# A change to a kernel

A Trainium2 kernel in Tile for eight cores. Each change is traced through the code before it is run; then its result is given, and at the end why.

## The inputs

From the reference program:

~~~python
D_MODEL = 1024
BATCH = 1
SEQ = 512
DEPTH = 1
CONV_DIM = 1024
CONV_WIDTH = 3
DIFF_HEADS = 8
DIFF_HEAD_DIM = 64
DIFF_V_DIM = 2 * DIFF_HEAD_DIM
Q_BLOCK = 128
N_BUCKETS = 32
MAX_DISTANCE = 128
MEM_LEN = 256
CROSS_HEADS = 4
CROSS_HEAD_DIM = D_MODEL // CROSS_HEADS
PEER_HEADS = 8
N_KEYS = 128
N_EXPERTS = N_KEYS * N_KEYS
PEER_TOPK = 16
PEER_DK = 256
PEER_DK_HALF = PEER_DK // 2
PEER_CHUNK = 128
IN_SPLITS = [CONV_DIM, CONV_DIM, CONV_DIM,
             DIFF_HEADS * 2 * DIFF_HEAD_DIM,
             DIFF_HEADS * 2 * DIFF_HEAD_DIM,
             DIFF_HEADS * DIFF_V_DIM,
             D_MODEL, D_MODEL]
IN_COLS = sum(IN_SPLITS)
kernel_name = "hybrid_conv_diffattn_peer_block"
~~~

The reference program's inputs, by name, type and shape, before any split over the cores:

~~~text
x: bfloat16 [1, 512, 1024]
mem: bfloat16 [1, 256, 1024]
norm_mix_g: bfloat16 [1, 1024]
w_in: bfloat16 [1, 1024, 8192]
conv_w: bfloat16 [1, 3, 1024]
w_conv_out: bfloat16 [1, 1024, 1024]
lambda_q1: bfloat16 [1, 64]
lambda_k1: bfloat16 [1, 64]
lambda_q2: bfloat16 [1, 64]
lambda_k2: bfloat16 [1, 64]
subln_g: bfloat16 [1, 128]
w_attn_out: bfloat16 [1, 1024, 1024]
w_mix_out: bfloat16 [1, 1024, 1024]
rel_bias: bfloat16 [32, 8]
norm_cross_g: bfloat16 [1, 1024]
norm_mem_g: bfloat16 [1, 1024]
w_cq: bfloat16 [1, 1024, 1024]
w_ckv: bfloat16 [1, 1024, 2048]
w_co: bfloat16 [1, 1024, 1024]
norm_ffn_g: bfloat16 [1, 1024]
w_pq: bfloat16 [1, 1024, 2048]
sub_keys: bfloat16 [1, 2, 8, 128, 128]
peer_u: bfloat16 [1, 16384, 1024]
peer_v: bfloat16 [1, 16384, 1024]
final_g: bfloat16 [1024]
~~~

## The kernel

This version passes the check below. Parts that the changes do not touch are left out, as marked.

~~~python
import math
import numpy as np
import concourse.bass as bass
from concourse import mybir
BF = mybir.dt.bfloat16
F16 = mybir.dt.float16
F32 = mybir.dt.float32
U16 = mybir.dt.uint16
I32 = mybir.dt.int32
AF = mybir.ActivationFunctionType
ALU = mybir.AluOpType
AX = mybir.AxisListType
ALL = ("core_a", "core_b", "hbm")
GROUPS = [list(range(8))]
def input_shard_spec():
    return {
        "peer_u": (None, ALL, None),
        "peer_v": (None, ALL, None),
        "rel_bias": (None, ALL),
    }
def _bucket_table():
    d = np.arange(-127, 256)
# ... lines 23 to 35 left out
def kernel(tc, ins, outs):
    nc = tc.nc
    pid = nc.sync.partition_id()
# ... lines 39 to 41 left out
    def act(o, i, f, **k):
        return nc.scalar.activation(o, i, f, **k)
    def tt(o, a, b, op, e=None):
        return (e or nc.vector).tensor_tensor(o, a, b, op)
    def stt(o, a, s, b, op0, op1, **k):
        return nc.vector.scalar_tensor_tensor(o, a, s, b, op0, op1, **k)
    def ts(o, a, s1, s2, op0, op1=None, e=None, **k):
        if op1 is None:
            return (e or nc.vector).tensor_scalar(o, a, s1, None, op0, **k)
        return (e or nc.vector).tensor_scalar(o, a, s1, s2, op0, op1, **k)
    mm = nc.tensor.matmul
    ident_np = nc.inline_tensor(np.eye(128, dtype=np.float32), name="c_ident")
    oh_np = nc.inline_tensor(_bucket_table(), name="c_oh")
    iota_np = nc.inline_tensor(np.tile(np.repeat(np.arange(128, dtype=np.float16), 16), (128, 1)), name="c_iota")
    slots = []
    for a in range(16):
        nb = 16 if a == 0 else 8 if a == 1 else 5 if a < 4 else 3 if a < 8 else 1
        slots += [(a, b) for b in range(nb)]
    NS = len(slots)
    slotid_np = nc.inline_tensor(np.tile(np.arange(NS, dtype=np.float32), (128, 1)), name="c_slot")
    fscr = nc.dram_tensor("fscr", [1, 384], F32)
    with tc.sbuf_pool(name="P", bufs=1) as P, tc.sbuf_pool(name="W", bufs=8) as W, tc.psum_pool(
        name="ps", bufs=1
    ) as PS:
        def pmm(shape=(128, 512), dt=F32, n="mm"):
            return PS.tile(list(shape), dt, name="mm", tag="mm", bufs=3)
        def ptp(shape, dt):
            return PS.tile(list(shape), dt, name="tp", tag="tp", bufs=2)
        def psm(shape, dt=F32):
            return PS.tile(list(shape), dt, name="sm", tag="sm", bufs=1)
        def pbig(shape, dt=F32):
            return PS.tile(list(shape), dt, name="bg", tag="bg", bufs=1)
        def w16(shape, dt=BF, n="w16"):
            return W.tile(list(shape), dt, name=n, tag="w16")
        pa_cm = tc.sbuf_pool(name="A", bufs=1)
        A = pa_cm.__enter__()
        def t2(shape, dt, n):
            return A.tile(list(shape), dt, name=n, tag="t2", bufs=6)
        ms_cm = tc.manual_schedule()
        ms_cm.__enter__()
        def gated(ins, dep):
            if dep is not None:
                tc.add_manual_dep(
                    ins.ins,
                    dep.ins.name,
                    mybir.DependencyInfo(mybir.DependencyClass.Sync, mybir.DependencyReason.DATA),
                    reason="load order",
                )
        warm = A.tile([128, 256], BF, name="warm")
        nc.vector.memset(warm[:], 0.0)
        wps = pbig((128, 256))
        for _ in range(18):
            mm(wps[:], warm[:, 0:128], warm[:], start=True, stop=True)
        identf = P.tile([128, 128], F32, name="identf")
        nc.gpsimd.dma_start(out=identf[:], in_=ident_np[:, :])
        gv0 = A.tile([8, 128], BF, name="gv0")
        nc.gpsimd.dma_start(out=gv0[:], in_=ins["norm_mix_g"][0].rearrange("(k p) -> k p", p=128))
        rb = A.tile([33, 1], BF, name="rb")
        nc.vector.memset(rb[:], 1.0)
        nc.gpsimd.dma_start(out=rb[0:32, :], in_=ins["rel_bias"][:, :])
        ohm = A.tile([33, 383], F32, name="ohm")
# ... lines 103 to 109 left out
        vecs = A.tile([48, 128], BF, name="vecs")
# ... lines 111 to 117 left out
        onesf = P.tile([128, 128], F32, name="onesf")
        nc.vector.memset(onesf[:], 1.0)
        onesb = P.tile([128, 128], BF, name="onesb")
        nc.vector.memset(onesb[:], 1.0)
        epst = P.tile([128, 3], F32, name="epst")
# ... lines 123 to 125 left out
        identb = P.tile([128, 128], BF, name="identb")
        identh = P.tile([128, 128], F16, name="identh")
        nc.vector.tensor_copy(identb[:], identf[:])
        nc.vector.tensor_copy(identh[:], identf[:])
        rbf = A.tile([33, 1], F32, name="rbf")
# ... lines 131 to 133 left out
        def load_in(*ss):
            for s in ss:
                nc.sync.dma_start(out=w_in[:, s], in_=wiv[:, s, :, bass.ds(col0, 128)])
        load_in(3, 4, 5)
        frow = A.tile([1, 383], F32, name="frow")
        hank = A.tile([128, 256], F32, name="hank")
# ... lines 140 to 142 left out
        def bias_row():
            fps = psm([1, 383])
            mm(fps[:], rbf[:], ohm[:], start=True, stop=True)
            nc.vector.tensor_copy(frow[:], fps[:])
            nc.sync.dma_start(out=fscr[:, 0:383], in_=frow[:])
            nc.sync.dma_start(out=hank[:], in_=bass.AP(fscr[:, :].tensor, 0, [[1, 128], [1, 256]]))
        def rstd_of(o, ss, n, eps):
            act(o, ss, AF.Ln, scale=1.0 / n, bias=epst[:, eps : eps + 1])
            act(o, o, AF.Exp, scale=-0.5)
        vt = P.tile([128, 48], F32, name="vt")
        gm1 = P.tile([128, 8], F32, name="gm1")
        tpv = ptp([128, 8], BF)
        nc.tensor.transpose(tpv[:], gv0[:], identb[0:8, 0:8])
        nc.vector.tensor_copy(gm1[:], tpv[:])
        def proj(s, p=None, lo=True, hi=True):
            p = p or pmm()
            for part, on in ((xhi, hi), (xlo, lo)):
# ... lines 160 to 169 left out
        ssx = A.tile([128, 4], F32, name="ssx")
        rx = A.tile([128, 4], F32, name="rx")
        R = A.tile([128, 512], F32, name="R")
        R8 = A.tile([128, 512], F32, name="R8")
        R2 = A.tile([128, 512], F32, name="R2")
        def xsq(tb):
            jq = t2([128, 1024], BF, "jq")
            act(jq[:], xn[tb][:], AF.Square, accum_out=ssx[:, tb : tb + 1])
        pq_, pk_ = pmm(), pmm()
        tps_ = {}
        def x_t(k):
            tps_[k] = tp = ptp([128, 512], BF)
            for tb in range(4):
                nc.tensor.transpose(tp[:, tb * 128 : tb * 128 + 128], xn[tb][:, k * 128 : k * 128 + 128], identb[:])
            if k:
                for _ in range(2):
                    mm(wps[:], warm[:, 0:128], warm[:], start=True, stop=True)
        def x_hl(k):
            tp = tps_[k]
            act(xhi[:, k], tp[:], AF.Copy, scale=gm1[:, k : k + 1])
            stt(xlo[:, k], tp[:], gm1[:, k : k + 1], xhi[:, k], ALU.mult, ALU.subtract)
        def qk_hi(p, s_, k):
            mm(p[:], w_in[:, s_, k], xhi[:, k], start=(k == 0), stop=False)
# ... lines 193 to 215 left out
        for s in range(2):
            nc.sync.dma_start(out=wkv[:, s], in_=wkvv[:, s, :, bass.ds(col0, 128)])
        xo = A.tile([64, 1024], BF, name="xo")
        nc.sync.dma_start(out=xo[:], in_=ins["x"][0, bass.ds(tok0, 64), :])
        keysn = P.tile([128, 16, 128], BF, name="keysn")
        def neww():
            return w16([128, 8, 1024])
        def loadw(t, name, ks=range(0, 8, 2), dep=None, c0=0):
            v = ins[name][0].rearrange("(k p) c -> p k c", p=128)
            for k in ks:
                gated(nc.sync.dma_start(out=t[:, k : k + 2], in_=v[:, k : k + 2, c0 : c0 + 1024]), dep)
# ... lines 227 to 232 left out
        uview = ins["peer_u"][0].rearrange("(i p) d -> p i d", p=128)
        uns = []
        def uload(n, dep=None):
            for _ in range(n):
                un = P.tile([128, 1024], BF, name="un", bufs=4)
                gated(nc.sync.dma_start(out=un[:], in_=uview[:, len(uns), :]), dep)
                uns.append(un)
        for tb in range(4):
            xsq(tb)
        rstd_of(rx[:], ssx[:], 1024, 0)
        proj(3, pq_, hi=False)
        proj(4, pk_, hi=False)
        rps = psm([128, 512])
        for tb in range(4):
            dg = A.tile([128, 128], F32, name="dg", bufs=4)
            ts(dg[:], identf[:], rx[:, tb : tb + 1], None, ALU.mult)
            mm(rps[:, tb * 128 : tb * 128 + 128], onesf[:], dg[:], start=True, stop=True)
        vv = A.tile([128, 4, 128], F16, name="vv")
# ... lines 251 to 257 left out
        def hilo(p, r, n):
            f = t2([128, 512], F32, n)
            hi = A.tile([128, 512], F16, name=n + "h")
            lo = A.tile([128, 512], F16, name=n + "l")
            tt(f[:], p[:], r[:], ALU.mult)
            act(hi[:], f[:], AF.Copy)
            tt(lo[:], f[:], hi[:], ALU.subtract)
            return hi, lo
# ... lines 266 to 273 left out
        subg = P.tile([128, 1], F32, name="subg")
        ts(subg[:], vt[:, 40:41], 0.8, None, ALU.mult)
        lp = P.tile([128, 2], F32, name="lp")
# ... lines 277 to 280 left out
        le = P.tile([128, 2], F32, name="le")
        act(le[:], lps[:], AF.Exp)
        nlam = P.tile([128, 1], F32, name="nlam")
        tt(nlam[:], le[:, 1:2], le[:, 0:1], ALU.subtract)
        ts(nlam[:], nlam[:], -0.2, None, ALU.add)
        DD = A.tile([128, 256], F32, name="DD")
        nc.vector.tensor_copy(DD[:], hank[:, ::-1])
        snz = P.tile([128, 8, 2, 64], F16, name="snz")
        sng = P.tile([128, 8, 2, 64], F32, name="sng")
        oT = P.tile([128, 512], F16, name="oT")
        rz_ = P.tile([128, 8, 2, 64], F16, name="rz_")
        ro = P.tile([128, 8, 64], F16, name="ro")
        rg = P.tile([128, 8, 2, 64], F32, name="rg")
        def send(cc_, sem, dst, src, pat, kind="rearrange"):
            inc = cc_.remote_dma_broadcast_einops(dst, src, remote_sem=sem, **{kind: pat})
            cc_.wait_inc(sem, inc, acquire=[dst])
        ab = {}
        def att_s(i):
            w = (i + 1) * 128
            S = pbig((128, 2, 512))
# ... lines 301 to 310 left out
            nm = A.tile([128, 2], F32, name="nm", bufs=2)
            nc.vector.tensor_reduce(nm[:], S[:, :, 0:w], AX.X, ALU.max, negate=True)
            pe = A.tile([128, 2, 512], F16, name="pe", bufs=2)
            z = A.tile([128, 2], F32, name="z", bufs=2)
            for c in range(2):
                act(pe[:, c, 0:w], S[:, c, 0:w], AF.Exp, bias=nm[:, c : c + 1], accum_out=z[:, c : c + 1])
            rz = A.tile([128, 3], F32, name="rz", bufs=2)
# ... lines 318 to 320 left out
            at = A.tile([128, 512], F16, name="at", bufs=2)
            stt(at[:, 0:w], pe[:, 1, 0:w], rz[:, 2:3], pe[:, 0, 0:w], ALU.mult, ALU.add)
            ab[i] = (at, rz)
        def att_p(i):
            at, rz = ab[i]
            tp = ptp([128, 4, 128], F16)
            for j in range(i + 1):
                nc.tensor.transpose(tp[:, j], at[:, j * 128 : j * 128 + 128], identh[:])
            aT = A.tile([128, 4, 128], F16, name="aT", bufs=2)
            act(aT[:, 0 : i + 1], tp[:, 0 : i + 1], AF.Copy)
            ab[i] = (aT, rz)
        def att_v(i):
# ... lines 333 to 336 left out
            sso = A.tile([128, 1], F32, name="sso", bufs=2)
            jk = A.tile([128, 128], F32, name="jk", bufs=2)
# ... lines 339 to 341 left out
            on = A.tile([128, 128], F16, name="on", bufs=2)
            ts(on[:], po[:], sso[:], None, ALU.mult)
            ab[i] = on
        def att_t(i):
            tp = ptp([128, 128], F16)
            nc.tensor.transpose(tp[:], ab[i][:], identh[:])
            return act(oT[:, i * 128 : i * 128 + 128], tp[:], AF.Copy, scale=subg[:])
        def bl(t):
            return t[:, 0:512].rearrange("p (s t) -> p s t", s=8)
        ssm = A.tile([128, 2], F32, name="ssm")
        rm = A.tile([128, 2], F32, name="rm")
        kvs = P.tile([128, 3, 256], F16, name="kvs")
        Rm = A.tile([128, 256], F32, name="Rm")
        def mem_stats():
            for tb in range(2):
                act(t2([128, 1024], BF, "jq")[:], mn[:, tb], AF.Square, accum_out=ssm[:, tb : tb + 1])
            rstd_of(rm[:], ssm[:], 1024, 0)
            rps = psm([128, 256])
            for tb in range(2):
                dg = A.tile([128, 128], F32, name="dg", bufs=4)
                ts(dg[:], identf[:], rm[:, tb : tb + 1], None, ALU.mult)
                mm(rps[:, tb * 128 : tb * 128 + 128], onesf[:], dg[:], start=True, stop=True)
            act(Rm[:], rps[:], AF.Copy)
        def mem_t(ks):
            for k in ks:
                tp = ptp([128, 256], BF)
                for tb in range(2):
                    nc.tensor.transpose(tp[:, tb * 128 : tb * 128 + 128], mn[:, tb, k * 128 : k * 128 + 128], identb[:])
                act(mhi[:, k], tp[:], AF.Copy, scale=gmem[:, k : k + 1])
                stt(mlo[:, k], tp[:], gmem[:, k : k + 1], mhi[:, k], ALU.mult, ALU.subtract)
        def mem_k():
            p = pmm((128, 256))
            for k in range(8):
                mm(p[:], wkv[:, 0, k], mhi[:, k], start=(k == 0), stop=False)
                mm(p[:], wkv[:, 0, k], mlo[:, k], start=False, stop=(k == 7))
            kf = A.tile([128, 256], F32, name="kf")
            tt(kf[:], p[:], Rm[:], ALU.mult)
            act(kvs[:, 0], kf[:], AF.Copy)
            tt(kvs[:, 1], kf[:], kvs[:, 0], ALU.subtract)
        def mem_v():
            p = pmm((128, 2, 128))
            for mt in range(2):
                ms = slice(mt * 128, mt * 128 + 128)
                for k in range(8):
                    mm(p[:, mt], mhi[:, k, ms], wkv[:, 1, k], start=(k == 0), stop=(k == 7))
            for mt in range(2):
                act(kvs[:, 2, mt * 128 : mt * 128 + 128], p[:, mt], AF.Copy, scale=rm[:, mt : mt + 1])
        mem_stats()
        ms_cm.__exit__(None, None, None)
        ET = mybir.EngineType
# ... lines 392 to 403 left out
        u = A.tile([128, 514], F32, name="u")
# ... lines 405 to 425 left out
        sz, so, sg_, sk = cc_.sems
        send(cc_, sz, rz_[:].rearrange("p r i t -> p r (i t)"), snz[:].rearrange("p r i t -> p r (i t)"), "R p S f -> S p R f")
        def gate(g, p):
            gt = t2([128, 512], F32, "gt")
            first = tt(gt[:], p[:], R[:], ALU.mult)
            ts(gt[:], gt[:], -80.0, None, ALU.max)
            act(gt[:], gt[:], AF.Exp, scale=-1.0)
            act(gt[:], gt[:], AF.Ln, bias=onesf[:, 0:1])
            act(sng[:, :, g, :], bl(gt), AF.Exp, scale=-1.0)
            return first
# ... lines 436 to 454 left out
        H0, H1 = range(0, 4), range(4, 8)
        def seg(ps, w, part, ks, first, last, cts=range(8), pos=None):
            for n, ct in enumerate(cts):
                o = ps[:, ct if pos is None else pos + n]
                for j, k in enumerate(ks):
                    mm(
                        o,
                        w[:, k, ct * 128 : ct * 128 + 128],
                        part[:, k],
                        start=(first and n == 0 and j == 0),
                        stop=(last and n == 7 and j == len(ks) - 1),
                    )
        py = pmm((128, 8, 64))
# ... lines 468 to 476 left out
        tp = ptp([128, 8, 64], BF)
        for k in range(8):
            nc.tensor.transpose(tp[:, k], xo[:, k * 128 : k * 128 + 128], identb[0:64, 0:64])
        xoT = P.tile([128, 8, 64], BF, name="xoT")
# ... lines 481 to 484 left out
        C_cm = tc.sbuf_pool(name="C", bufs=1, reuse_waits="tile")
        C = C_cm.__enter__()
        def c2(n, dt=F32, shape=(128, 8, 64)):
            return C.tile(list(shape), dt, name=n, tag="c2", bufs=5)
        def c1(n, dt=F16, shape=(128, 8, 64)):
            return C.tile(list(shape), dt, name=n, tag="c1", bufs=6)
        wco, wpqa, wpqb = neww(), neww(), neww()
        loadw(wco, "w_co", dep=g1)
        nc.sync.dma_start(out=keysn[:], in_=ins["sub_keys"][0].rearrange("c h (nb j) d -> (c h nb) j d", j=16))
        for ks in ((0, 2), (4, 6)):
            loadw(wpqa, "w_pq", ks)
            loadw(wpqb, "w_pq", ks, c0=1024)
        hfa = C.tile([128, 8, 8, 64], F16, name="hfa")
        hx = tc.collective(replica_groups=GROUPS, shared_outs=[hfa[:]], sems=1)
        hc_ = hx.__enter__()
        UT = [w16([128, 8, 8, 128])]
        udone = [0]
        def utr(n, e=None):
            for _ in range(n):
                i = udone[0]
                if i == 16:
                    return
                udone[0] += 1
                tp = ptp([128, 8, 128], BF)
                for k in range(8):
                    nc.tensor.transpose(tp[:, k], uns[i][:, k * 128 : k * 128 + 128], identb[:])
                if e == "act" or (e is None and i % 2):
                    act(UT[i // 8][:, i % 8], tp[:], AF.Copy)
                else:
                    nc.vector.tensor_copy(UT[i // 8][:, i % 8], tp[:])
        def lin2(ps, w, hi, lo, first=True, mid=None):
            seg(ps, w, hi, H0, first, False)
            seg(ps, w, hi, H1, False, lo is None)
            if mid:
                mid()
            if lo is not None:
                seg(ps, w, lo, H0, False, False)
                seg(ps, w, lo, H1, False, True)
        def b8(v, n=8):
            return v.unsqueeze(1).to_broadcast([128, n, 64])
        def b64(v):
            return v.unsqueeze(2).to_broadcast([128, v.shape[1], 64])
        def halves():
            return (slice(0, 4), slice(4, 8))
        def split(f, n, outh=None):
            hi = c1(n + "h")
            lo = c1(n + "l")
            return hi, lo
        def sqsum(px):
            sq = c1("sq", BF)
            for h in halves():
                act(sq[:, h], px[:, h], AF.Square)
            def mid():
                ss = psm([128, 64])
                for k in range(8):
                    mm(ss[:], onesb[:], sq[:, k], start=(k == 0), stop=(k == 7))
                mid.ss = ss
            return mid
# ... lines 543 to 558 left out
        lin2(px1, wmix, mgh, mgl, first=False)
# ... lines 560 to 567 left out
        mid = sqsum(px1)
# ... lines 569 to 571 left out
        rc = C.tile([128, 64], F32, name="rc")
        def mid_c():
            mid()
            act(rc[:], mid.ss[:], AF.Ln, scale=1.0 / 1024, bias=epst[:, 0:1])
            act(rc[:], rc[:], AF.Exp, scale=-0.5, bias=epst[:, 2:3])
        pcq = pmm((128, 8, 64))
        lin2(pcq, wcq, hch, hcl, mid=mid_c)
# ... lines 579 to 590 left out
        px2 = pmm((128, 8, 64))
        for hl in range(2):
# ... lines 593 to 600 left out
            nmx = C.tile([128, 1], F32, name="nmx", bufs=2)
            nc.vector.tensor_reduce(nmx[:], Sx[hl][:], AX.X, ALU.max, negate=True)
            zx = C.tile([128, 1], F32, name="zx", bufs=2)
# ... lines 604 to 609 left out
        def xpt(hl):
            tp = ptp([128, 2, 128], F16)
            for mt in range(2):
                nc.tensor.transpose(tp[:, mt], pxn[:, hl, mt * 128 : mt * 128 + 128], identh[:])
            act(pT[:, hl], tp[:], AF.Copy)
        def xpv(hl):
            for hp in range(2):
                for dt in range(2):
                    kt = 4 * hl + 2 * hp + dt
                    for mt in range(2):
                        mm(
                            pco[:, kt],
                            kva[:, kt, 512 + mt * 128 : 512 + mt * 128 + 128],
                            pT[:, hl, mt, hp * 64 : hp * 64 + 64],
                            start=(mt == 0),
                            stop=(mt == 1),
                        )
            nc.vector.tensor_copy(coT[:, 4 * hl : 4 * hl + 4], pco[:, 4 * hl : 4 * hl + 4])
        keysT = C.tile([128, 16, 128], BF, name="keysT")
        kview = keysT[:].rearrange("p a (nb j) -> p (a nb) j", j=16)
        def keys_t(qs):
            for q4 in qs:
                tp = ptp([128, 4, 128], BF)
                for j in range(4):
                    nc.tensor.transpose(tp[:, j], keysn[:, q4 * 4 + j], identb[:])
                act(kview[:, :, q4 * 4 : q4 * 4 + 4], tp[:].rearrange("p j a -> p a j"), AF.Copy)
        mm(px2[:], identf[:], x1s[:], start=True, stop=False)
        keys_t((0, 1))
        xpt(0)
        keys_t((2,))
        xpv(0)
        xpt(1)
        keys_t((3,))
        xpv(1)
        seg(px2, wco, coT, H0, False, False)
        seg(px2, wco, coT, H1, False, True)
        xg = c1("xg")
        for h in halves():
            tt(xg[:, h], px2[:, h], b64(gffn[:, h]), ALU.mult)
        mid = sqsum(px2)
        utr(1, "act")
        x2s = P.tile([128, 8, 64], F32, name="x2s")
        order = [0, 4, 1, 5, 2, 6, 3, 7]
        cts = [2 * h + c for h in order for c in range(2)]
        pqq = pbig((128, 16, 64))
        hfh = c1("hfh")
        rf = C.tile([128, 64], F32, name="rf")
        def seg16(ks, first, last):
            for n, ct in enumerate(cts):
                w, c0 = (wpqa, ct * 128) if ct < 8 else (wpqb, ct * 128 - 1024)
                for j, k in enumerate(ks):
                    mm(
                        pqq[:, n],
                        w[:, k, c0 : c0 + 128],
                        xg[:, k],
                        start=(first and j == 0 and n % 8 == 0),
                        stop=(last and j == 3 and n % 8 == 7),
                    )
        seg16(H0, True, False)
        mid()
        rstd_of(rf[:], mid.ss[:], 1024, 0)
        for h in halves():
            tt(hfh[:, h], xg[:, h], b8(rf[:], 4), ALU.mult)
        hfd = hfa[:].rearrange("p r k t -> p r (k t)")
        hinc = hc_.remote_dma_broadcast_einops(
            hfd, hfh[:].rearrange("p k t -> p (k t)"), remote_sem=hc_.sems[0], repeat="R p f -> S p R f"
        )
        hc_.wait_inc(hc_.sems[0], hinc, acquire=[hfd])
        hx.__exit__(None, None, None)
        seg16(H1, False, True)
        utr(1, "act")
        uload(4)
        qf = C.tile([128, 16, 64], F16, name="qf")
        sc = keysn[:].rearrange("p a b -> p (a b)").bitcast(F32).rearrange("p (g n) -> p g n", g=8)
        for q4 in range(4):
            qs = slice(q4 * 4, q4 * 4 + 4)
            gl = tt(qf[:, qs], pqq[:, qs], b8(rf[:], 4), ALU.mult)
        for q4 in range(4):
            psc = pmm((128, 2, 128))
            for n in range(4):
                hh, c = n // 2, n % 2
                h = order[q4 * 2 + hh]
                mm(psc[hh * 64 : hh * 64 + 64, c], qf[:, q4 * 4 + n], keysT[:, c * 8 + h], start=True, stop=True)
            act(sc[:, q4 * 2 : q4 * 2 + 2], psc[:], AF.Copy)
        act(x2s[:], px2[:], AF.Copy)
        uload(8, gl)
        iota = C.tile([128, 128, 16], F16, name="iota")
        nc.sync.dma_start(out=iota[:].rearrange("p i t -> p (i t)"), in_=iota_np[:, :])
        slot = C.tile([128, NS], F32, name="slot")
        nc.sync.dma_start(out=slot[:], in_=slotid_np[:, :])
        v16 = C.tile([128, 8, 16], F32, name="v16")
        i16 = C.tile([128, 8, 16], U16, name="i16")
        for g0 in range(0, 8, 2):
            gs = (g0, g0 + 1)
            s2 = [C.tile([128, 128], F32, name="s2", bufs=4) for _ in gs]
            for g in gs:
                nc.vector.max(v16[:, g, 0:8], sc[:, g])
            for n, g in enumerate(gs):
                nc.vector.match_replace(s2[n][:], v16[:, g, 0:8], sc[:, g], -3.0e38)
            for n, g in enumerate(gs):
                nc.vector.max(v16[:, g, 8:16], s2[n][:])
            for n, g in enumerate(gs):
                nc.vector.max_index(i16[:, g, 0:8], v16[:, g, 0:8], sc[:, g])
                nc.vector.max_index(i16[:, g, 8:16], v16[:, g, 8:16], s2[n][:])
        utr(4, "act")
        actt = w16([128, 16, 512])
        last_act = [None]
        def umm(lo, hi):
            for i in range(lo, hi):
                p = pmm((128, 4, 8, 16))
                for k in range(8):
                    mm(
                        p[:],
                        UT[i // 8][:, i % 8, k],
                        hfa[:, :, k, :].rearrange("p r (q t) -> p q r t", q=4),
                        start=(k == 0),
                        stop=(k == 7),
                    )
                last_act[0] = act(actt[:, i], p[:].rearrange("p q r t -> p (q r t)"), AF.Gelu)
        for i in range(5):
            umm(i, i + 1)
            if i == 0:
                UT.append(w16([128, 8, 8, 128]))
            utr(2, "act")
        V2 = []
        vview = ins["peer_v"][0].rearrange("(i p) d -> p i d", p=128)
        for half in range(2):
            t = w16([128, 8, 1024])
            for k in range(0, 8, 2):
                nc.sync.dma_start(out=t[:, k : k + 2], in_=vview[:, half * 8 + k : half * 8 + k + 2, :])
            V2.append(t)
        v4 = v16[:].rearrange("p (h c) k -> p h c k", c=2)
        i4 = C.tile([128, 4, 2, 16], F32, name="i4")
        nc.vector.tensor_copy(i4[:], i16[:].rearrange("p (h c) k -> p h c k", c=2))
        ts(i4[:, :, 0], i4[:, :, 0], 128.0, None, ALU.mult)
        cand = C.tile([128, 4, NS], F32, name="cand")
        ce = C.tile([128, 4, NS], F32, name="ce")
        off = 0
        for a0, na, nb in ((0, 1, 16), (1, 1, 8), (2, 2, 5), (4, 4, 3), (8, 8, 1)):
            def sl(t):
                return t[:, :, off : off + na * nb].rearrange("p h (a b) -> p h a b", b=nb)
            def av(t):
                return t[:, :, 0, a0 : a0 + na].unsqueeze(3).to_broadcast([128, 4, na, nb])
            def bv(t):
                return t[:, :, 1, 0:nb].unsqueeze(2).to_broadcast([128, 4, na, nb])
            tt(sl(cand), av(v4), bv(v4), ALU.add)
            tt(sl(ce), av(i4), bv(i4), ALU.add)
            off += na * nb
        tsv = C.tile([128, 4, 16], F32, name="tsv")
        tci = C.tile([128, 4, 16], U16, name="tci")
        s3 = [C.tile([128, NS], F32, name="s3", bufs=4) for _ in range(4)]
        for h in range(4):
            nc.vector.max(tsv[:, h, 0:8], cand[:, h])
        for h in range(4):
            nc.vector.match_replace(s3[h][:], tsv[:, h, 0:8], cand[:, h], -3.0e38)
        for h in range(4):
            nc.vector.max(tsv[:, h, 8:16], s3[h][:])
        for h in range(4):
            nc.vector.max_index(tci[:, h, 0:8], tsv[:, h, 0:8], cand[:, h])
            nc.vector.max_index(tci[:, h, 8:16], tsv[:, h, 8:16], s3[h][:])
        sg = C.tile([128, 4, 16], F32, name="sg")
        tt(sg[:], tsv[:], tsv[:, :, 0:1].to_broadcast([128, 4, 16]), ALU.subtract)
        act(sg[:], sg[:], AF.Exp)
        tcf = C.tile([128, 4, 16], F32, name="tcf")
        nc.vector.tensor_copy(tcf[:], tci[:])
        sel = C.tile([128, 64], F32, name="sel")
        for h in range(4):
            for k in range(16):
                jk2 = C.tile([128, NS], F32, name="jk2", bufs=6)
                stt(
                    jk2[:],
                    slot[:],
                    tcf[:, h, k : k + 1],
                    ce[:, h],
                    ALU.is_equal,
                    ALU.mult,
                    accum_out=sel[:, h * 16 + k : h * 16 + k + 1],
                )
        zs = C.tile([128, 4], F32, name="zs")
        nc.vector.tensor_reduce(zs[:], sg[:], AX.X, ALU.add)
        nc.vector.reciprocal(zs[:], zs[:])
        selh = C.tile([128, 3, 64], F16, name="selh")
        tt(
            selh[:, 2].rearrange("p (h k) -> p h k", h=4),
            sg[:],
            zs[:].unsqueeze(2).to_broadcast([128, 4, 16]),
            ALU.mult,
        )
        seli = C.tile([128, 3, 64], I32, name="seli")
        nc.vector.tensor_copy(seli[:, 0], sel[:])
        ts(seli[:, 1], seli[:, 0], 7, None, ALU.logical_shift_right)
        ts(seli[:, 2], seli[:, 0], 127, None, ALU.bitwise_and)
        nc.vector.tensor_copy(selh[:, 0:2], seli[:, 1:3])
        umm(5, 10)
        tps = ptp([128, 3, 64], F16)
        for j in range(3):
            for hh in range(2):
                hs = slice(hh * 64, hh * 64 + 64)
                nc.tensor.transpose(tps[hs, j], selh[hs, j], identh[hs, hs])
        selT = C.tile([128, 3, 64], F16, name="selT")
        nc.vector.tensor_copy(selT[:], tps[:])
        Grecv = w16([128, 4, 8, 16, 16])
        ohb = w16([128, 2, 2, 128, 16], F16)
        Gown = w16([128, 4, 8, 16, 16])
        yw = w16([128, 2, 4, 8, 128])
        fa = w16([128, 8, 1024])
        def onehots(q):
            o = ohb[:, q % 2]
            qs = slice(q * 16, q * 16 + 16)
            for j in range(2):
                tt(o[:, j], iota[:], selT[:, j, qs].unsqueeze(1).to_broadcast([128, 128, 16]), ALU.is_equal)
            tt(o[:, 0], o[:, 0], selT[:, 2, qs].unsqueeze(1).to_broadcast([128, 128, 16]), ALU.mult)
        def gmm(q):
            o = ohb[:, q % 2]
            for t0, n, pg in ((0, 4, None), (4, 4, None), (8, 8, None)):
                pg = pbig((128, n, 128)) if n == 8 else ptp((128, n, 128), F32)
                for r in range(n):
                    t = t0 + r
                    mm(pg[:, r], o[:, 1, :, t], o[:, 0, :, t], start=True, stop=True)
                act(
                    Gown[:, q].rearrange("p c i t -> p (c i) t")[:, :, t0 : t0 + n],
                    pg[:].rearrange("p q e -> p e q"),
                    AF.Copy,
                )
        def wmul(q, i0=0, i1=16):
            a3 = actt[:, i0:i1, q * 128 : q * 128 + 128].rearrange("p i (r t) -> p i r t", r=8)
            tt(a3, a3, Grecv[:, q, :, i0:i1].rearrange("p r i t -> p i r t"), ALU.mult)
        def vmm(q, half, mid=None):
            p = pmm((128, 4, 128))
            for d in range(4):
                if mid and d == 2:
                    mid()
                dt = half * 4 + d
                for i in range(16):
                    mm(
                        p[:, d],
                        V2[i // 8][:, i % 8, dt * 128 : dt * 128 + 128],
                        actt[:, i, q * 128 : q * 128 + 128],
                        start=(i == 0),
                        stop=(i == 15),
                    )
            o = yw[:, 0, q].rearrange("p s (d t) -> p d s t", d=8)[:, half * 4 : half * 4 + 4]
            pv = p[:].rearrange("p d (s t) -> p d s t", s=8)
            nc.vector.tensor_copy(o[:, 0:2], pv[:, 0:2])
            act(o[:, 2:4], pv[:, 2:4], AF.Copy)
        gx = tc.collective(replica_groups=GROUPS, shared_outs=[Grecv[:]], sems=4)
        gc_ = gx.__enter__()
        def gsend(q):
            send(
                gc_,
                gc_.sems[q],
                Grecv[:, q].rearrange("p r i t -> p r (i t)"),
                Gown[:, q].rearrange("p c i t -> p c (i t)"),
                "R p S f -> S p R f",
            )
        onehots(0)
        onehots(1)
        umm(10, 12)
        gmm(0)
        gsend(0)
        onehots(2)
        umm(12, 13)
        gmm(1)
        gsend(1)
        onehots(3)
        umm(13, 15)
        gmm(2)
        gsend(2)
        umm(15, 16)
        nc.scalar.preload_act_table_set("natural_log_exp_and_others")
        wmul(0, 0, 8)
        wmul(0, 8, 14)
        wmul(0, 14, 16)
        gmm(3)
        gsend(3)
        wmul(1)
        vmm(0, 0)
        vmm(0, 1)
        gx.__exit__(None, None, None)
        yx = tc.collective(replica_groups=GROUPS, shared_outs=[yw[:, 1], fa[:]], sems=8)
        yc = yx.__enter__()
        def ysend(q):
            send(yc, yc.sems[q], yw[:, 1, q], yw[:, 0, q], "R p S f -> S p R f")
# ... lines 893 to 895 left out
        def fin_a(q):
            qs = slice(q * 16, q * 16 + 16)
            py = psm([128, 8, 16])
            mm(py[:], identf[:], x2s[:, :, qs], start=True, stop=False)
            for r in range(8):
                mm(py[:], identb[:], yw[:, 1, q, r], start=False, stop=(r == 7))
            sq = C.tile([128, 8, 16], BF, name="sqf", bufs=2)
            act(sq[:], py[:], AF.Square)
            xf = C.tile([128, 8, 16], F16, name="xf", bufs=2)
            tt(xf[:], py[:], gfin.unsqueeze(2).to_broadcast([128, 8, 16]), ALU.mult)
            fs[q] = sq, xf
        def fin_b(q):
# ... lines 908 to 912 left out
            r = C.tile([16, 1], F32, name="rfin", bufs=2)
# ... lines 914 to 946 left out
~~~

## The check

Each version is built for the chip and then run in the instruction-level simulator with its race detector on. The run must end, and the outputs must be finite and agree with the reference within bounds. A version can fail by a data race, a semaphore race, a deadlock, NaN or inf, wrong values, a read of memory that it has not written, or a refusal by the build. The simulator fills memory that was never written with NaN and refuses most reads of bytes that still belong to an earlier tile. Tile gives a tile its slot at its first write; tiles of one tag take their slots in the order in which the code first writes them, while other ready work may be reordered; a deadlock over slots is found when the kernel is built.

## Change 1, to the kernel above

~~~diff
--- before.py
+++ after.py
@@ -217,7 +217,8 @@
             nc.sync.dma_start(out=wkv[:, s], in_=wkvv[:, s, :, bass.ds(col0, 128)])
         xo = A.tile([64, 1024], BF, name="xo")
         nc.sync.dma_start(out=xo[:], in_=ins["x"][0, bass.ds(tok0, 64), :])
-        keysn = P.tile([128, 16, 128], BF, name="keysn")
+        keysn = P.tile([128, 2, 128], BF, name="keysn")
+        wpq = P.tile([128, 8, 256], BF, name="wpq")
         def neww():
             return w16([128, 8, 1024])
         def loadw(t, name, ks=range(0, 8, 2), dep=None, c0=0):
@@ -236,7 +237,7 @@
             for _ in range(n):
                 un = P.tile([128, 1024], BF, name="un", bufs=4)
                 gated(nc.sync.dma_start(out=un[:], in_=uview[:, len(uns), :]), dep)
-                uns.append(un)
+                uns.append(un[:])
         for tb in range(4):
             xsq(tb)
         rstd_of(rx[:], ssx[:], 1024, 0)
@@ -488,16 +489,23 @@
             return C.tile(list(shape), dt, name=n, tag="c2", bufs=5)
         def c1(n, dt=F16, shape=(128, 8, 64)):
             return C.tile(list(shape), dt, name=n, tag="c1", bufs=6)
-        wco, wpqa, wpqb = neww(), neww(), neww()
+        wco, una = neww(), neww()
         loadw(wco, "w_co", dep=g1)
-        nc.sync.dma_start(out=keysn[:], in_=ins["sub_keys"][0].rearrange("c h (nb j) d -> (c h nb) j d", j=16))
-        for ks in ((0, 2), (4, 6)):
-            loadw(wpqa, "w_pq", ks)
-            loadw(wpqb, "w_pq", ks, c0=1024)
+        nc.sync.dma_start(
+            out=keysn[:],
+            in_=ins["sub_keys"][0][:, bass.ds(pid, 1)].rearrange("c h n d -> (h n) c d"),
+        )
+        nc.sync.dma_start(
+            out=wpq[:],
+            in_=ins["w_pq"][0].rearrange("(k p) c -> p k c", p=128)[:, :, bass.ds(pid * 256, 256)],
+        )
+        for n in range(0, 8, 2):
+            nc.sync.dma_start(out=una[:, n : n + 2], in_=uview[:, 4 + n : 6 + n, :])
+        uns += [una[:, n] for n in range(8)]
         hfa = C.tile([128, 8, 8, 64], F16, name="hfa")
         hx = tc.collective(replica_groups=GROUPS, shared_outs=[hfa[:]], sems=1)
         hc_ = hx.__enter__()
-        UT = [w16([128, 8, 8, 128])]
+        UT = [w16([128, 8, 8, 128]), w16([128, 8, 8, 128])]
         udone = [0]
         def utr(n, e=None):
             for _ in range(n):
@@ -625,47 +633,29 @@
                             stop=(mt == 1),
                         )
             nc.vector.tensor_copy(coT[:, 4 * hl : 4 * hl + 4], pco[:, 4 * hl : 4 * hl + 4])
-        keysT = C.tile([128, 16, 128], BF, name="keysT")
-        kview = keysT[:].rearrange("p a (nb j) -> p (a nb) j", j=16)
-        def keys_t(qs):
-            for q4 in qs:
-                tp = ptp([128, 4, 128], BF)
-                for j in range(4):
-                    nc.tensor.transpose(tp[:, j], keysn[:, q4 * 4 + j], identb[:])
-                act(kview[:, :, q4 * 4 : q4 * 4 + 4], tp[:].rearrange("p j a -> p a j"), AF.Copy)
+        keysT = C.tile([128, 2, 128], BF, name="keysT")
         mm(px2[:], identf[:], x1s[:], start=True, stop=False)
-        keys_t((0, 1))
+        utr(1, "act")
         xpt(0)
-        keys_t((2,))
+        uload(4)
+        utr(1, "dve")
         xpv(0)
         xpt(1)
-        keys_t((3,))
+        utr(1, "dve")
         xpv(1)
         seg(px2, wco, coT, H0, False, False)
         seg(px2, wco, coT, H1, False, True)
-        xg = c1("xg")
+        xg = c2("xg")
+        mid = sqsum(px2)
         for h in halves():
             tt(xg[:, h], px2[:, h], b64(gffn[:, h]), ALU.mult)
-        mid = sqsum(px2)
-        utr(1, "act")
+        tp = ptp([128, 2, 128], BF)
+        for c in range(2):
+            nc.tensor.transpose(tp[:, c], keysn[:, c], identb[:])
+        nc.vector.tensor_copy(keysT[:], tp[:])
         x2s = P.tile([128, 8, 64], F32, name="x2s")
-        order = [0, 4, 1, 5, 2, 6, 3, 7]
-        cts = [2 * h + c for h in order for c in range(2)]
-        pqq = pbig((128, 16, 64))
         hfh = c1("hfh")
         rf = C.tile([128, 64], F32, name="rf")
-        def seg16(ks, first, last):
-            for n, ct in enumerate(cts):
-                w, c0 = (wpqa, ct * 128) if ct < 8 else (wpqb, ct * 128 - 1024)
-                for j, k in enumerate(ks):
-                    mm(
-                        pqq[:, n],
-                        w[:, k, c0 : c0 + 128],
-                        xg[:, k],
-                        start=(first and j == 0 and n % 8 == 0),
-                        stop=(last and j == 3 and n % 8 == 7),
-                    )
-        seg16(H0, True, False)
         mid()
         rstd_of(rf[:], mid.ss[:], 1024, 0)
         for h in halves():
@@ -676,30 +666,50 @@
         )
         hc_.wait_inc(hc_.sems[0], hinc, acquire=[hfd])
         hx.__exit__(None, None, None)
-        seg16(H1, False, True)
-        utr(1, "act")
-        uload(4)
-        qf = C.tile([128, 16, 64], F16, name="qf")
-        sc = keysn[:].rearrange("p a b -> p (a b)").bitcast(F32).rearrange("p (g n) -> p g n", g=8)
-        for q4 in range(4):
-            qs = slice(q4 * 4, q4 * 4 + 4)
-            gl = tt(qf[:, qs], pqq[:, qs], b8(rf[:], 4), ALU.mult)
-        for q4 in range(4):
-            psc = pmm((128, 2, 128))
-            for n in range(4):
-                hh, c = n // 2, n % 2
-                h = order[q4 * 2 + hh]
-                mm(psc[hh * 64 : hh * 64 + 64, c], qf[:, q4 * 4 + n], keysT[:, c * 8 + h], start=True, stop=True)
-            act(sc[:, q4 * 2 : q4 * 2 + 2], psc[:], AF.Copy)
         act(x2s[:], px2[:], AF.Copy)
-        uload(8, gl)
+        utr(16)
+        actt = w16([128, 16, 512])
+        V2 = []
+        vview = ins["peer_v"][0].rearrange("(i p) d -> p i d", p=128)
+        for half in range(2):
+            t = w16([128, 8, 1024])
+            for k in range(0, 8, 2):
+                nc.sync.dma_start(out=t[:, k : k + 2], in_=vview[:, half * 8 + k : half * 8 + k + 2, :])
+            V2.append(t)
+        qf = C.tile([128, 4, 2, 128], F16, name="qf")
+        sc = C.tile([128, 8, 128], F32, name="sc")
+        def query(q):
+            p = pmm((128, 2, 128))
+            for c in range(2):
+                for k in range(8):
+                    mm(
+                        p[:, c],
+                        wpq[:, k, c * 128 : c * 128 + 128],
+                        hfa[:, :, k, q * 16 : q * 16 + 16],
+                        start=(k == 0),
+                        stop=(k == 7),
+                    )
+            nc.vector.tensor_copy(qf[:, q], p[:])
+        def scores(q):
+            p = psm((128, 2, 128))
+            for c in range(2):
+                mm(p[:, c], qf[:, q, c], keysT[:, c], start=True, stop=True)
+            act(sc[:, 2 * q : 2 * q + 2], p[:], AF.Copy)
+        query(0)
+        query(1)
+        scores(0)
+        query(2)
+        scores(1)
+        query(3)
+        scores(2)
+        scores(3)
         iota = C.tile([128, 128, 16], F16, name="iota")
         nc.sync.dma_start(out=iota[:].rearrange("p i t -> p (i t)"), in_=iota_np[:, :])
         slot = C.tile([128, NS], F32, name="slot")
         nc.sync.dma_start(out=slot[:], in_=slotid_np[:, :])
         v16 = C.tile([128, 8, 16], F32, name="v16")
         i16 = C.tile([128, 8, 16], U16, name="i16")
-        for g0 in range(0, 8, 2):
+        def top_keys(g0):
             gs = (g0, g0 + 1)
             s2 = [C.tile([128, 128], F32, name="s2", bufs=4) for _ in gs]
             for g in gs:
@@ -711,8 +721,6 @@
             for n, g in enumerate(gs):
                 nc.vector.max_index(i16[:, g, 0:8], v16[:, g, 0:8], sc[:, g])
                 nc.vector.max_index(i16[:, g, 8:16], v16[:, g, 8:16], s2[n][:])
-        utr(4, "act")
-        actt = w16([128, 16, 512])
         last_act = [None]
         def umm(lo, hi):
             for i in range(lo, hi):
@@ -726,89 +734,85 @@
                         stop=(k == 7),
                     )
                 last_act[0] = act(actt[:, i], p[:].rearrange("p q r t -> p (q r t)"), AF.Gelu)
-        for i in range(5):
-            umm(i, i + 1)
-            if i == 0:
-                UT.append(w16([128, 8, 8, 128]))
-            utr(2, "act")
-        V2 = []
-        vview = ins["peer_v"][0].rearrange("(i p) d -> p i d", p=128)
-        for half in range(2):
-            t = w16([128, 8, 1024])
-            for k in range(0, 8, 2):
-                nc.sync.dma_start(out=t[:, k : k + 2], in_=vview[:, half * 8 + k : half * 8 + k + 2, :])
-            V2.append(t)
         v4 = v16[:].rearrange("p (h c) k -> p h c k", c=2)
         i4 = C.tile([128, 4, 2, 16], F32, name="i4")
-        nc.vector.tensor_copy(i4[:], i16[:].rearrange("p (h c) k -> p h c k", c=2))
-        ts(i4[:, :, 0], i4[:, :, 0], 128.0, None, ALU.mult)
         cand = C.tile([128, 4, NS], F32, name="cand")
         ce = C.tile([128, 4, NS], F32, name="ce")
-        off = 0
-        for a0, na, nb in ((0, 1, 16), (1, 1, 8), (2, 2, 5), (4, 4, 3), (8, 8, 1)):
-            def sl(t):
-                return t[:, :, off : off + na * nb].rearrange("p h (a b) -> p h a b", b=nb)
-            def av(t):
-                return t[:, :, 0, a0 : a0 + na].unsqueeze(3).to_broadcast([128, 4, na, nb])
-            def bv(t):
-                return t[:, :, 1, 0:nb].unsqueeze(2).to_broadcast([128, 4, na, nb])
-            tt(sl(cand), av(v4), bv(v4), ALU.add)
-            tt(sl(ce), av(i4), bv(i4), ALU.add)
-            off += na * nb
         tsv = C.tile([128, 4, 16], F32, name="tsv")
         tci = C.tile([128, 4, 16], U16, name="tci")
-        s3 = [C.tile([128, NS], F32, name="s3", bufs=4) for _ in range(4)]
-        for h in range(4):
-            nc.vector.max(tsv[:, h, 0:8], cand[:, h])
-        for h in range(4):
-            nc.vector.match_replace(s3[h][:], tsv[:, h, 0:8], cand[:, h], -3.0e38)
-        for h in range(4):
-            nc.vector.max(tsv[:, h, 8:16], s3[h][:])
-        for h in range(4):
-            nc.vector.max_index(tci[:, h, 0:8], tsv[:, h, 0:8], cand[:, h])
-            nc.vector.max_index(tci[:, h, 8:16], tsv[:, h, 8:16], s3[h][:])
         sg = C.tile([128, 4, 16], F32, name="sg")
-        tt(sg[:], tsv[:], tsv[:, :, 0:1].to_broadcast([128, 4, 16]), ALU.subtract)
-        act(sg[:], sg[:], AF.Exp)
         tcf = C.tile([128, 4, 16], F32, name="tcf")
-        nc.vector.tensor_copy(tcf[:], tci[:])
-        sel = C.tile([128, 64], F32, name="sel")
-        for h in range(4):
-            for k in range(16):
-                jk2 = C.tile([128, NS], F32, name="jk2", bufs=6)
-                stt(
-                    jk2[:],
-                    slot[:],
-                    tcf[:, h, k : k + 1],
-                    ce[:, h],
-                    ALU.is_equal,
-                    ALU.mult,
-                    accum_out=sel[:, h * 16 + k : h * 16 + k + 1],
-                )
+        sel = C.tile([128, 4, 16], F32, name="sel")
         zs = C.tile([128, 4], F32, name="zs")
-        nc.vector.tensor_reduce(zs[:], sg[:], AX.X, ALU.add)
-        nc.vector.reciprocal(zs[:], zs[:])
-        selh = C.tile([128, 3, 64], F16, name="selh")
-        tt(
-            selh[:, 2].rearrange("p (h k) -> p h k", h=4),
-            sg[:],
-            zs[:].unsqueeze(2).to_broadcast([128, 4, 16]),
-            ALU.mult,
-        )
-        seli = C.tile([128, 3, 64], I32, name="seli")
-        nc.vector.tensor_copy(seli[:, 0], sel[:])
-        ts(seli[:, 1], seli[:, 0], 7, None, ALU.logical_shift_right)
-        ts(seli[:, 2], seli[:, 0], 127, None, ALU.bitwise_and)
-        nc.vector.tensor_copy(selh[:, 0:2], seli[:, 1:3])
-        umm(5, 10)
-        tps = ptp([128, 3, 64], F16)
-        for j in range(3):
-            for hh in range(2):
-                hs = slice(hh * 64, hh * 64 + 64)
-                nc.tensor.transpose(tps[hs, j], selh[hs, j], identh[hs, hs])
+        selh = C.tile([128, 4, 3, 16], F16, name="selh")
+        seli = C.tile([128, 4, 3, 16], I32, name="seli")
+        selr = C.tile([64, 8, 48], F16, name="selr")
         selT = C.tile([128, 3, 64], F16, name="selT")
-        nc.vector.tensor_copy(selT[:], tps[:])
+        def top_pairs(pr):
+            qs = slice(pr * 2, pr * 2 + 2)
+            nc.vector.tensor_copy(i4[:, qs], i16[:].rearrange("p (h c) k -> p h c k", c=2)[:, qs])
+            ts(i4[:, qs, 0], i4[:, qs, 0], 128.0, None, ALU.mult)
+            off = 0
+            for a0, na, nb in ((0, 1, 16), (1, 1, 8), (2, 2, 5), (4, 4, 3), (8, 8, 1)):
+                def sl(t):
+                    return t[:, qs, off : off + na * nb].rearrange("p h (a b) -> p h a b", b=nb)
+                def av(t):
+                    return t[:, qs, 0, a0 : a0 + na].unsqueeze(3).to_broadcast([128, 2, na, nb])
+                def bv(t):
+                    return t[:, qs, 1, 0:nb].unsqueeze(2).to_broadcast([128, 2, na, nb])
+                tt(sl(cand), av(v4), bv(v4), ALU.add)
+                tt(sl(ce), av(i4), bv(i4), ALU.add)
+                off += na * nb
+            hs = (pr * 2, pr * 2 + 1)
+            s3 = {h: C.tile([128, NS], F32, name="s3", bufs=4) for h in hs}
+            for h in hs:
+                nc.vector.max(tsv[:, h, 0:8], cand[:, h])
+            for h in hs:
+                nc.vector.match_replace(s3[h][:], tsv[:, h, 0:8], cand[:, h], -3.0e38)
+            for h in hs:
+                nc.vector.max(tsv[:, h, 8:16], s3[h][:])
+            for h in hs:
+                nc.vector.max_index(tci[:, h, 0:8], tsv[:, h, 0:8], cand[:, h])
+                nc.vector.max_index(tci[:, h, 8:16], tsv[:, h, 8:16], s3[h][:])
+            tt(sg[:, qs], tsv[:, qs], tsv[:, qs, 0:1].to_broadcast([128, 2, 16]), ALU.subtract)
+            act(sg[:, qs], sg[:, qs], AF.Exp)
+            nc.vector.tensor_copy(tcf[:, qs], tci[:, qs])
+            for h in hs:
+                for k in range(16):
+                    jk2 = C.tile([128, NS], F32, name="jk2", bufs=6)
+                    stt(
+                        jk2[:],
+                        slot[:],
+                        tcf[:, h, k : k + 1],
+                        ce[:, h],
+                        ALU.is_equal,
+                        ALU.mult,
+                        accum_out=sel[:, h, k : k + 1],
+                    )
+            nc.vector.tensor_reduce(zs[:, qs], sg[:, qs], AX.X, ALU.add)
+            nc.vector.reciprocal(zs[:, qs], zs[:, qs])
+            tt(selh[:, qs, 2], sg[:, qs], zs[:, qs].unsqueeze(2).to_broadcast([128, 2, 16]), ALU.mult)
+            nc.vector.tensor_copy(seli[:, qs, 0], sel[:, qs])
+            ts(seli[:, qs, 1], seli[:, qs, 0], 7, None, ALU.logical_shift_right)
+            ts(seli[:, qs, 2], seli[:, qs, 0], 127, None, ALU.bitwise_and)
+            nc.vector.tensor_copy(selh[:, qs, 0:2], seli[:, qs, 1:3])
         Grecv = w16([128, 4, 8, 16, 16])
+        gx = tc.collective(replica_groups=GROUPS, shared_outs=[Grecv[:], selr[:]], sems=6)
+        gc_ = gx.__enter__()
+        def sel_send(pr):
+            send(
+                gc_,
+                gc_.sems[4 + pr],
+                selr[pr * 32 : pr * 32 + 32],
+                selh[:, 2 * pr : 2 * pr + 2].rearrange("p q j k -> p q (j k)"),
+                "R (S t) q f -> S (q t) R f",
+            )
+        def sel_t(pr):
+            ps_ = slice(pr * 32, pr * 32 + 32)
+            tps = ptp([128, 3, 32], F16)
+            for j in range(3):
+                nc.tensor.transpose(tps[:, j], selr[ps_, :, j * 16 : j * 16 + 16], identh[ps_, ps_])
+            act(selT[:, :, ps_], tps[:], AF.Copy)
         ohb = w16([128, 2, 2, 128, 16], F16)
         Gown = w16([128, 4, 8, 16, 16])
         yw = w16([128, 2, 4, 8, 128])
@@ -852,8 +856,6 @@
             pv = p[:].rearrange("p d (s t) -> p d s t", s=8)
             nc.vector.tensor_copy(o[:, 0:2], pv[:, 0:2])
             act(o[:, 2:4], pv[:, 2:4], AF.Copy)
-        gx = tc.collective(replica_groups=GROUPS, shared_outs=[Grecv[:]], sems=4)
-        gc_ = gx.__enter__()
         def gsend(q):
             send(
                 gc_,
@@ -862,29 +864,39 @@
                 Gown[:, q].rearrange("p c i t -> p c (i t)"),
                 "R p S f -> S p R f",
             )
+        top_keys(0)
+        top_keys(2)
+        top_pairs(0)
+        sel_send(0)
+        umm(0, 7)
+        top_keys(4)
+        top_keys(6)
+        sel_t(0)
         onehots(0)
+        umm(7, 9)
+        top_pairs(1)
+        sel_send(1)
         onehots(1)
-        umm(10, 12)
+        umm(9, 10)
         gmm(0)
         gsend(0)
+        umm(10, 13)
+        sel_t(1)
         onehots(2)
-        umm(12, 13)
+        umm(13, 14)
         gmm(1)
         gsend(1)
+        umm(14, 16)
+        nc.scalar.preload_act_table_set("natural_log_exp_and_others")
+        wmul(0)
+        vmm(0, 0)
         onehots(3)
-        umm(13, 15)
         gmm(2)
         gsend(2)
-        umm(15, 16)
-        nc.scalar.preload_act_table_set("natural_log_exp_and_others")
-        wmul(0, 0, 8)
-        wmul(0, 8, 14)
-        wmul(0, 14, 16)
+        wmul(1)
+        vmm(0, 1)
         gmm(3)
         gsend(3)
-        wmul(1)
-        vmm(0, 0)
-        vmm(0, 1)
         gx.__exit__(None, None, None)
         yx = tc.collective(replica_groups=GROUPS, shared_outs=[yw[:, 1], fa[:]], sems=8)
         yc = yx.__enter__()
~~~

### Trace

1. Hunks in order.
- `keysn` shrinks from 4096 to 512 bytes per partition. `wpq` [128,8,256] BF (4096 bytes) is new in P.
- `uns` now holds access patterns instead of tiles.
- `wco, una` replace `wco, wpqa, wpqb` in tag `w16`. One head of `sub_keys` and 256 columns of `w_pq` are loaded, using `pid`. `una` takes expert blocks 4 to 11. `UT` has both tiles at once.
- `keysT` shrinks, `uload(4)` and three `utr` calls move up, `xg` moves from `c1` to `c2`, and `seg16` and `pqq` go.
- `query`/`scores` compute one head for all 512 tokens from `hfa`. `sc` becomes its own tile. The V2 loads move up.
- `top_keys` and `top_pairs` cut selection into parts.
- `selr` joins `gx`, which gets 6 semaphores and opens earlier. `sel_send`/`sel_t` are new.
- The tail order of `umm`, `gmm`, `gsend`, `wmul` and `vmm` changes.

2. Expert block indices. The old loads after the setup were `uload(4)` and `uload(8, gl)`, 12 of 16, so four entries exist beforehand. `una[:, n : n + 2]` reads `uview[:, 4 + n : 6 + n]` for n = 0,2,4,6, giving blocks 4 to 11, and `uns +=` adds eight. The moved `uload(4)` starts at `len(uns)` = 12 and ends at 15. `utr` takes i = 0 to 4 singly, then `utr(16)` runs i = 5 to 15 and returns at 16. `una[:, 7]` serves i = 11, and `uns[i][:, k*128:...]` slices a [128,1024] pattern in every case. The index is right at both ends.

3. Do the four `un` slots lock? Loads 12 to 15 need blocks 0 to 3 transposed. Blocks 0 to 3 are done by single calls, block 3 by the `utr(1, "dve")` right after `uload(4)`. That transpose reads only block 3, already loaded, and `identb`. It does not need load 15. No circle is formed.

4. Slots of `w16`, eight of them. First writes in code order are wco, una, UT0, UT1, V2a, V2b, then actt at `umm(0,7)`, ohb at `onehots(0)`, Gown at `gmm(0)`, Grecv at `gsend(0)` or at the opening of `gx`, yw at `vmm(0,0)`, and fa. wco ends with the `px2` segments and una with block 11. UT0, UT1, V2a, V2b, actt, Grecv, ohb and Gown make exactly 8. yw would be the ninth, but its first write follows `umm(14, 16)`, the last reader of UT1, while UT0 ended at `umm(7,9)`. fa then takes the other freed slot: V2a, V2b, actt, Grecv, ohb, Gown, yw, fa is again 8. Opening `gx` early puts Grecv ahead of actt, and the count stays 8. Weight tiles in left-out lines precede all this; the new group requests one fewer tile before UT0.

5. Key and query geometry. The old rearrange `c h (nb j) d` shows `sub_keys` with 2, 8, 128, 128. The new slice gives `(h n) c d` = (128, 2, 128), matching `keysn`. `transpose(tp[:, c], keysn[:, c])` puts d on partitions. Old `ct = 2h + c` meant head h owns columns 256h to 256h+255, so `bass.ds(pid * 256, 256)` is head `pid`. `pid` comes from `nc.sync` and the loads run on `nc.sync`. Neither input is in `input_shard_spec`, so all heads are present on each core.

6. `query(q)` reads `hfa[:, :, k, q*16 : q*16+16]`, [128,8,16], into `p[:, c]`, [128,128]. Is the differing rank accepted? `fin_a` already has `mm(py[:], identb[:], yw[:, 1, q, r], ...)` with out [128,8,16] against [128,128], in a version that builds and runs. For c = 1 the start flag clears the written bits of the bank that also holds c = 0. The Trainium skill's PSUM page says the data stays, and c = 0 adds nothing more. `scores` fills [128,2,128] F32, 1 KiB, in the single `sm` bank. `mid.ss` was last read by `rstd_of`. Output partition is r*16+t and `sc[:, 2*q + c]` is indexed as `v4` expects.

7. `hfa` is read after `hc_.wait_inc(..., acquire=[hfd])`, as a tile dependency that both `query` and `umm` carry. `xg` is now F32, so `hfh` is rounded only once. `sqsum(px2)` on ScalarE and the `xg` product on VectorE read one bank; the language serialises two engines on a bank. The `c2` occupants in left-out lines cannot be counted; `xg` ends with `hfh`.

8. Selection. `top_keys(0)` and `(2)` fill g = 0 to 3, which are q = 0, 1; `top_pairs(0)` reads exactly `qs` = 0:2. `top_keys(4)`, `(6)` precede `top_pairs(1)`. Candidate columns add up: 16+8+10+12+8 = 54 = NS. All broadcast shapes carry 2 in place of 4. `sel[:, h, k:k+1]` covers 2×16 per part before `seli[:, qs, 0]` reads it. `seli[:, qs, 1:3]` is [128,2,2,16], as is `selh[:, qs, 0:2]`. Indices up to 127 are exact in F16.

9. Transfer of selections. The source is [128, 2, 48] with partition S*16+t. Pattern `"R (S t) q f -> S (q t) R f"` gives 2*16 = 32 rows, 8 senders, 48 values, equal to `selr[pr*32 : pr*32+32]`. Row pr*32 + ql*16 + t is local token q*16+t, as `onehots` slices `selT`. Could this misaddress? The Trainium skill's DMA page says a non-leading dim that steps partitions is misread on the SBUF side. A single copy with q on source columns and destination partitions would have that defect; one copy per q would not. The printed code states only the logical map, and the expansion belongs to the helper. This remains an unproved risk, not a finding.

10. `sel_t(pr)` transposes [32, 8×16] with `identh[ps_, ps_]`, starting at partition 0 or 32, which are legal row starts. Out is [128, 32], partition r*16+k: 128 selections per token, the sum `gmm` makes over partitions. Two-byte transposes write pairs: 32 columns, even, starts at 64-byte steps, so every pair is aligned. All writers of `selr` are awaited by `acquire`, and all 8 senders fill 48 values, so no byte stays NaN.

11. Semaphores. `gsend` uses sems 0 to 3 and `sel_send` uses 4 and 5, each once, inside `sems=6`. Within `gx`, no wait shares a semaphore with a second transfer. `gx` exits after `gsend(3)`, and `hx` exits before `gx` opens.

12. Tail order. `ohb[:, q % 2]`: `onehots(2)` follows `gmm(0)`, and `onehots(3)` follows `gmm(1)`. `wmul(0)` follows `gsend(0)` and `umm(14, 16)`, so all sixteen `actt` blocks are written. `vmm(0, 0)` then reads chunk 0, and `wmul(1)` follows `gsend(1)`. Across cores, each wait follows that core's own earlier sends, so the symmetric programs advance. `wmul` of chunks 2 and 3 is in the tail, partly left out.

13. Space. P gains 512 bytes; C loses 3584 in `keysT` and gains 4096 in `sc` and 768 in `selr`. Growth is about 1.8 KiB and the total cannot be formed.

14. Weighing. Indices, slots, semaphores and shapes close. The riskiest new access is the partition-regrouping write into `selr`; the line `hc`-style `wait_inc(sem, inc, acquire=[dst])` in `send` orders its reader, while its expansion stays unseen. Should it fail, wrong values or a build refusal would come first. The forecast is a pass.

Verdict before the run: it passes the check (chance of passing: 69 in 100).

### Result

The version was refused by the build.

~~~text
AssertionError: matmul: the stationary operand (lhsT) lowers to [[384, 32], [48, 8], [1, 16]], which must be a [K, M] pattern with exactly one free dimension (got 3 dims including the partition dim); slice or rearrange lhsT so its free dims merge (the compiler back end: "RHS AP can only have one free dimension")
~~~

## Trying a fix

The message refuses a stationary operand that lowers to [[384, 32], [48, 8], [1, 16]]. A `selr` row holds 8*48 = 384 elements, `ps_` names 32 rows, and `selr[ps_, :, j * 16 : j * 16 + 16]` takes 16 values from each of 8 sender blocks, 48 apart. Since 16 is not 48, the two free dims cannot merge. The transpose in the new `sel_t` uses this slice as its stationary operand; step 10 read it as [32, 8×16] and checked only partitions, pairs and written bytes. A repair can put the 8 sender blocks of one j side by side. A VectorE copy into a j-major tile does so and leaves the already accepted remote pattern alone. The printed stationary operands in `query`, `scores` and `gmm` each have one free dim.

~~~diff
--- before.py
+++ after.py
@@ -748,4 +748,5 @@
         seli = C.tile([128, 4, 3, 16], I32, name="seli")
         selr = C.tile([64, 8, 48], F16, name="selr")
+        selc = C.tile([64, 3, 128], F16, name="selc")
         selT = C.tile([128, 3, 64], F16, name="selT")
         def top_pairs(pr):
@@ -810,7 +811,11 @@
         def sel_t(pr):
             ps_ = slice(pr * 32, pr * 32 + 32)
+            nc.vector.tensor_copy(
+                selc[ps_].rearrange("p j (r k) -> p j r k", r=8),
+                selr[ps_].rearrange("p r (j k) -> p j r k", j=3),
+            )
             tps = ptp([128, 3, 32], F16)
             for j in range(3):
-                nc.tensor.transpose(tps[:, j], selr[ps_, :, j * 16 : j * 16 + 16], identh[ps_, ps_])
+                nc.tensor.transpose(tps[:, j], selc[ps_, j], identh[ps_, ps_])
             act(selT[:, :, ps_], tps[:], AF.Copy)
         ohb = w16([128, 2, 2, 128, 16], F16)
~~~

`selc[ps_, j]` is 32 rows of 128 adjacent values, so one free dim remains, and its order r*16+k is the one that the old slice meant. The copy reads `selr` and so waits for the announced count, and F16 to F16 changes no value. It adds 768 bytes per partition to C, whose total is not printed. The regrouping write into `selr` and the space total could still hide a second fault, but a pass is the likelier outcome. Chance of passing: 72 in 100.

The patched version was refused by the build.

~~~text
ValueError: Not enough space for pool "A" with 46.96875 kb per partition, max_allocated=0 in MemoryType.SB. There was 46.71875 kb per partition left
Pool allocated at kernel.py:77
~~~

### A second try, on top of the first

The run no longer shows the stationary-operand refusal; a space fault that it hid now shows, one that the added C tile cannot have caused. Pool A asks for 46.96875 KiB with 46.71875 left, 256 bytes short. The change adds a 4096-byte `wpq` to P and takes only 3584 off `keysn`, so P grew by 512. C has grown too: `sc` +4096, `selr` +768, `selc` +768, `keysT` -3584, a net 2048, and its printed tiles alone come to about 47.7 KiB, so it would likely be refused next. A repair must free enough space for both. `x2s` and `qf` are 2048 bytes each, exactly one `c2` slot, and are written when earlier `c2` tiles have likely ended. This keeps every load and buffer count of the change.

~~~diff
--- before.py
+++ after.py
@@ -654,5 +654,5 @@
             nc.tensor.transpose(tp[:, c], keysn[:, c], identb[:])
         nc.vector.tensor_copy(keysT[:], tp[:])
-        x2s = P.tile([128, 8, 64], F32, name="x2s")
+        x2s = c2("x2s")
         hfh = c1("hfh")
         rf = C.tile([128, 64], F32, name="rf")
@@ -677,5 +677,5 @@
                 nc.sync.dma_start(out=t[:, k : k + 2], in_=vview[:, half * 8 + k : half * 8 + k + 2, :])
             V2.append(t)
-        qf = C.tile([128, 4, 2, 128], F16, name="qf")
+        qf = c2("qf", F16, (128, 4, 2, 128))
         sc = C.tile([128, 8, 128], F32, name="sc")
         def query(q):
~~~

P shrinks by 2048 bytes, so pool A fits with 1792 to spare. C loses the separate 2048 of `qf` and returns to its size before the change, with more room than then. `x2s` now holds one of five `c2` slots until `fin_a`, and `qf` holds one until `scores(3)`; three stay free for left-out lines. Left-out users of that tag and the unseen expansion of the `selr` write are the remaining risks. Chance of passing: 77 in 100.

The patched version passed the check.

The patched version passed; it was not run on a chip. Together the patches cure both faults for the check: the stationary operand has one free dim, and the pools fit. No run tested the moves of `x2s` and `qf` apart, so the need for the second is not proven. The try guessed that `c2` tiles in left-out lines had ended. The patch gives up the separate storage of both tiles and adds one VectorE copy per `sel_t`. Laying out `selh` and `selr` so that sender and k merge would be another place to mend.

## Why change 1 failed

The rule comes from the first message: lhsT must be `[K, M]` with exactly one free dimension, and the data operand of a transpose lowers to lhsT. Two free dims merge only if the outer step equals the inner count times the inner step. Before the change the transpose read `selh[hs, j]`, one contiguous run of 64 values, so nothing had to merge.

The second fault is one of space. P, W and pool A are open at once, so A must fit in what P and W leave. Before the change the smaller P left A a margin of 256 bytes, half of what the change added to P.

On a chip. The build refuses this version, so no program exists and nothing reaches a chip.

The trace in hindsight. Step 10 went wrong. It quoted "[32, 8×16]" and counted 128 columns, but checked only partition start, output pairs and written bytes. It assumed that 8 by 16 acts as one free dimension. `selr = C.tile([64, 8, 48], F16, name="selr")` beside `j * 16 : j * 16 + 16` leaves 32 elements between senders.

Step 6 asked about differing rank only for the moving operand and output. Its precedent, `yw[:, 1, q, r]`, says nothing of a stationary one. The other printed transposes take sources whose free part is one run, such as `keysn[:, c]`; `gmm` passes `o[:, 1, :, t]`, one strided dim.

Step 13 counted the growth of P and C rightly and said that the total could not be formed, yet step 14 weighed no risk of space. That risk was the second fault.

Step 9 doubted the regrouping send, and step 14 called it the riskiest new access. Step 14's claim that shapes close was false for this stationary operand. The patched version keeps the pattern `"R (S t) q f -> S (q t) R f"` and passes, so that suspicion was not the fault.

Step 4's order of slots had no part in either refusal.

To carry over. When a change feeds a slice of a multi-dimensional tile to a matmul or transpose as the stationary operand, write out its steps and counts and check that the free dims merge into one: each outer step must equal the inner count times the inner step. When a change makes a long-lived pool grow and the total cannot be formed, count every pool open beside it as at risk.
